# A change to a kernel

A Trainium2 kernel in Tile for eight cores. Each change is traced through the code before it is run; then its result is given, and at the end why.

## The inputs

From the reference program:

~~~python
D_MODEL = 1024
BATCH = 1
SEQ = 2048
DEPTH = 2
HEAD_DIM = 64
Q_HEADS = 8
KV_HEADS = 2
GROUP = Q_HEADS // KV_HEADS
ATTN_WIDTH = Q_HEADS * HEAD_DIM
KV_WIDTH = KV_HEADS * HEAD_DIM
WINDOW = 128
BLOCK = 128
POOL_WIDTH = D_MODEL - ATTN_WIDTH
POOL_WINDOWS = (2, 4, 8, 16)
POOL_GROUPS = len(POOL_WINDOWS)
POOL_GC = POOL_WIDTH // POOL_GROUPS
EVEN_IN = ATTN_WIDTH + 2 * KV_WIDTH + ATTN_WIDTH + POOL_WIDTH + POOL_WIDTH
EVEN_MIX = ATTN_WIDTH + POOL_WIDTH
CONV_WIDTH = D_MODEL
CONV_K = 31
ODD_IN = 3 * CONV_WIDTH
EPS = 1e-6
NEG = -1e30
N_EVEN = (DEPTH + 1) // 2
N_ODD = DEPTH // 2
kernel_name = "hybrid_swa_pool_conformer_sandwich"
_drawn_inputs = setup_float32
def setup_float32(seed: int = 0) -> dict:
    key = jax.random.key(0)
    ks = jax.random.split(key, 16)
    f32 = jnp.float32
    nrm = lambda k, shape, s: jax.random.normal(k, shape, f32) * s
    return {
        'x': nrm(ks[0], (BATCH, SEQ, D_MODEL), 1.0),
        'pre_norm': 1.0 + nrm(ks[1], (DEPTH, D_MODEL), 0.05),
        'post_norm': 1.0 + nrm(ks[2], (DEPTH, D_MODEL), 0.05),
        'a_w_in': nrm(ks[3], (N_EVEN, D_MODEL, EVEN_IN), D_MODEL ** -0.5),
        'a_sinks': nrm(ks[4], (N_EVEN, Q_HEADS), 0.5),
        'b_pool_w': nrm(ks[5], (N_EVEN, POOL_GROUPS, POOL_GC, POOL_GC), POOL_GC ** -0.5),
        'b_pool_scale': 1.0 + nrm(ks[6], (N_EVEN, POOL_WIDTH), 0.1),
        'ab_w_out': nrm(ks[7], (N_EVEN, EVEN_MIX, D_MODEL), EVEN_MIX ** -0.5),
        'c_w_in': nrm(ks[8], (N_ODD, D_MODEL, ODD_IN), D_MODEL ** -0.5),
        'c_dw_w': nrm(ks[9], (N_ODD, CONV_K, 1, CONV_WIDTH), CONV_K ** -0.5),
        'c_dw_b': nrm(ks[10], (N_ODD, CONV_WIDTH), 0.02),
        'c_ln_g': 1.0 + nrm(ks[11], (N_ODD, CONV_WIDTH), 0.05),
        'c_ln_b': nrm(ks[12], (N_ODD, CONV_WIDTH), 0.02),
        'c_w_out': nrm(ks[13], (N_ODD, CONV_WIDTH, D_MODEL), CONV_WIDTH ** -0.5),
    }
def setup_float32(seed=0):
    import zlib
    import numpy as np
    out = dict(_drawn_inputs(seed))
    spreads = {}
    factors = {'a_sinks': 4.598, 'c_ln_b': 4.863}
    for name, (base, spread) in spreads.items():
        noise = np.random.default_rng([zlib.crc32(name.encode()), seed]).standard_normal(out[name].shape)
        drawn = base * np.exp(spread * noise) if base else spread * noise
        out[name] = __import__('jax').numpy.asarray(drawn.astype(out[name].dtype))
    for name, factor in factors.items():
        out[name] = (out[name] * factor).astype(out[name].dtype)
    return out
def setup_inputs():
    return {k: jnp.asarray(v).astype(jnp.bfloat16) for k, v in setup_float32(0).items()}
~~~

## The kernel

This version passes the check below.

~~~python
import numpy as np
import ml_dtypes
import concourse.bass as bass
import concourse.tile as tile
from concourse import mybir
from concourse.libnrt import PhysicalAddress, logical_to_physical_core_id
from concourse.replica_groups import get_dma_mask_from_physical
BF = mybir.dt.bfloat16
F32 = mybir.dt.float32
AF = mybir.ActivationFunctionType
ALU = mybir.AluOpType
AX = mybir.AxisListType
D = 1024
EPS = 1e-6
NEG = -1e30
GROUPS = [list(range(8))]
def input_shard_spec():
    return {}
def _tables():
    bf = ml_dtypes.bfloat16
    ident = np.eye(128, dtype=np.float32)
    q = np.arange(128)[:, None]
    j = np.arange(128)[None, :]
    prev = (j > q)
    dist = np.where(prev, 128 + q - j, q - j).astype(np.float32)
    slopes = 2.0 ** (-8.0 * np.arange(1, 9) / 8)
    bias = np.stack([-s * dist for s in slopes], axis=1).reshape(128, 1024)
    lt = (q <= j).astype(np.float32)
    m32 = np.tile(np.eye(32, dtype=np.float32), (4, 1))
    ca = np.concatenate([ident, m32], axis=1)
    cb = np.concatenate([bias, np.tile(lt, (1, 4)), prev.astype(np.float32) * NEG], axis=1)
    pm = np.tile(prev, (1, 4)).astype(np.int16)
    percore = np.zeros((8, 128, 66), np.float32)
    for c in range(8):
        percore[c, :, 0] = 1.0 if c > 0 else 0.0
        percore[c, :, 1] = 0.0 if c > 0 else 1.0
        for g, w in enumerate((2, 4, 8, 16)):
            for t in range(16):
                cnt = min(w, t + 1) if c == 0 else w
                percore[c, :, 2 + g * 16 + t] = w / cnt
    return ca.astype(bf), cb.astype(bf), pm, percore
def kernel(tc, ins, outs):
    nc = tc.nc
    V, S, G, T = nc.vector, nc.scalar, nc.gpsimd, nc.tensor
    out = outs[0]
    ca_np, cb_np, pm_np, pc_np = _tables()
    ca_d = nc.inline_tensor(ca_np, "k_ca")
    cb_d = nc.inline_tensor(cb_np, "k_cb")
    pm_d = nc.inline_tensor(pm_np, "k_pm")
    pc_d = nc.inline_tensor(pc_np, "k_pc")
    NCB = cb_np.shape[1]
    x = ins["x"]
    pid = nc.partition_id()
    pidg = G.partition_id()
    from contextlib import ExitStack
    with ExitStack() as es:
        wp = es.enter_context(tc.sbuf_pool(name="wp", bufs=1))
        ps = es.enter_context(tc.psum_pool(name="ps", bufs=8))
        wk = es.enter_context(tc.sbuf_pool(name="wk", bufs=2))
        dp = es.enter_context(tc.tile_pool(name="dp", bufs=1, space=bass.MemoryType.DRAM))
        s0 = ExitStack()
        l0 = s0.enter_context(tc.sbuf_pool(name="l0", bufs=1))
        def bank(shape, dt=F32):
            return ps.tile(shape, dt, name="bank", tag="bank")
        wA = l0.tile([128, 8, 2304], BF, name="wA")
        wO = l0.tile([128, 8, D], BF, name="wO")
        xs = wp.tile([128, 3, D], BF, name="xs")
        ca = wp.tile([128, ca_np.shape[1]], BF, name="ca")
        nc.scalar.dma_start(out=ca[:], in_=ca_d[:, :])
        ident, m32 = ca[:, 0:128], ca[:, 128:160]
        rowsA = l0.tile([16, 128], BF, name="rowsA")
        nc.scalar.dma_start(out=rowsA[:], in_=ins["pre_norm"].rearrange("l (n p) -> (l n) p", p=128))
        for t in (2, 1):
            nc.sync.dma_start(out=xs[:, t, :], in_=x[0, bass.ds(pid * 256 + (t - 1) * 128, 128), :])
        nc.sync.dma_start(out=xs[:, 0, :], in_=x[0, bass.ds(((pid + 7) % 8) * 256 + 128, 128), :])
        aw = ins["a_w_in"][0].rearrange("(k p) n -> p k n", p=128)
        nc.sync.dma_start(out=wA[:, :, 512:768], in_=aw[:, :, 512:768])
        pc = wp.tile([128, 66], F32, name="pc")
        nc.sync.dma_start(out=pc[:], in_=pc_d[bass.ds(pid, 1), :, :].rearrange("o p f -> p (o f)"))
        dww = wp.tile([31, D], BF, name="dww")
        nc.sync.dma_start(out=dww[:], in_=ins["c_dw_w"][0, :, 0, :])
        cb = l0.tile([128, NCB], BF, name="cb")
        nc.sync.dma_start(out=cb[:], in_=cb_d[:, :])
        bias = cb[:, 0:1024].rearrange("p (h j) -> p h j", h=8)
        ltm = cb[:, 1024:1536]
        negp = cb[:, 1536:1664]
        pmk = l0.tile([128, 512], mybir.dt.int16, name="pmk")
        nc.sync.dma_start(out=pmk[:], in_=pm_d[:, :])
        nc.sync.dma_start(out=wA[:, :, 0:512], in_=aw[:, :, 0:512])
        sink = wp.tile([128, 8], BF, name="sink")
        nc.sync.dma_start(out=sink[:], in_=ins["a_sinks"][0:1, :].partition_broadcast(128))
        rowsB = l0.tile([28, 128], BF, name="rowsB")
        r0 = 0
        for src, n in ((ins["b_pool_scale"][0, :], 4), (ins["c_dw_b"][0, :], 8),
                       (ins["c_ln_g"][0, :], 8), (ins["c_ln_b"][0, :], 8)):
            nc.sync.dma_start(out=rowsB[r0:r0 + n, :], in_=src.rearrange("(n p) -> n p", p=128))
            r0 += n
        for lo, hi in ((1280, 1792), (768, 1280), (1792, 2304)):
            nc.sync.dma_start(out=wA[:, :, lo:hi], in_=aw[:, :, lo:hi])
        pw = l0.tile([128, 4, 128], BF, name="pw")
        nc.sync.dma_start(out=pw[:], in_=ins["b_pool_w"][0].rearrange("g c d -> c g d"))
        ow = ins["ab_w_out"][0]
        nc.sync.dma_start(out=wO[0:64, 0:4, :], in_=ow[0:256, :].rearrange("(k p) n -> p k n", p=64))
        nc.sync.dma_start(out=wO[64:128, 0:4, :], in_=ow[256:512, :].rearrange("(k p) n -> p k n", p=64))
        nc.sync.dma_start(out=wO[:, 4:8, :], in_=ow[512:1024, :].rearrange("(k p) n -> p k n", p=128))
        pgs = wp.tile([128, 2, D], BF, name="pgs")
        for l in range(2):
            nc.sync.dma_start(out=pgs[:, l, :], in_=ins["post_norm"][l:l + 1, :].partition_broadcast(128))
        wab = wp.tile([128, 8, 2048], BF, name="wab")
        wg = wp.tile([128, 8, 1024], BF, name="wg")
        cw = ins["c_w_in"][0].rearrange("(k p) n -> p k n", p=128)
        for lo in (1024, 0, 1536, 512):
            nc.sync.dma_start(out=wab[:, :, lo:lo + 512], in_=cw[:, :, lo:lo + 512])
        nc.sync.dma_start(out=wg[:], in_=cw[:, :, 2048:3072])
        junk = wp.tile([128, D], BF, name="junk")
        ones = wp.tile([128, 1], BF, name="ones")
        V.memset(ones[:], 1.0)
        onesf = wp.tile([128, 128], F32, name="onesf")
        V.memset(onesf[:], 1.0)
        dum = wp.tile([128, 1], F32, name="dum")
        onesb = wp.tile([128, 128], BF, name="onesb")
        V.memset(onesb[:], 1.0)
        nhalf = wp.tile([128, 4], F32, name="nhalf")
        G.memset(nhalf[:], -0.5)
        def rstd_of(r, ss, more=0.0):
            G.tensor_scalar(r, ss, more, EPS, ALU.add, ALU.add)
            G.tensor_tensor(r, r, nhalf[:, 0:1], ALU.pow)
        ms = es.enter_context(tc.manual_schedule(engines={mybir.EngineType.PE, mybir.EngineType.Activation,
                                                          mybir.EngineType.DVE, mybir.EngineType.Pool}))
        S.activation(dum[:], onesf[:, 0:1], AF.Exp)
        vpa = bank([128, 16], BF)
        T.transpose(vpa[:], rowsA[:], ident[0:16, 0:16])
        pre = wp.tile([128, 16], F32, name="pre")
        V.tensor_copy(pre[:], vpa[:])
        g0, g1 = pre[:, 0:8], pre[:, 8:16]
        def to_features(xn, gvec, dst, c0):
            tp = bank([128, 8, 128], BF)
            for k in range(8):
                T.transpose(tp[:, k, :], xn[:, k * 128:(k + 1) * 128], ident)
            V.tensor_tensor(dst[:, 0:5, c0:c0 + 128], tp[:, 0:5], gvec[:, 0:5].unsqueeze(2).broadcast_to([128, 5, 128]), ALU.mult)
            for k in range(5, 8):
                S.activation(dst[:, k, c0:c0 + 128], tp[:, k], AF.Copy, scale=gvec[:, k:k + 1])
        hT = l0.tile([128, 8, 384], BF, name="hT")
        ss0 = wp.tile([128, 3], F32, name="ss0")
        rs0 = wp.tile([128, 3], F32, name="rs0")
        xn0 = []
        S.activation(junk[:], xs[:, 2, :], AF.Square, scale=1.0 / 32, accum_out=ss0[:, 2:3])
        pooled = l0.tile([128, 4, 256], BF, name="pooled")
        V.tensor_tensor_reduce(pooled[:].rearrange("p g s -> p (g s)"), xs[:, 1, :], xs[:, 1, :], 1.0 / D, 0.0, ALU.mult, ALU.add, ss0[:, 1:2])
        S.activation(junk[:], xs[:, 0, :], AF.Square, scale=1.0 / 32, accum_out=ss0[:, 0:1])
        for t in (2, 1, 0):
            rstd_of(rs0[:, t:t + 1], ss0[:, t:t + 1])
            xn = wk.tile([128, D], BF, name="xn", tag="xn%d" % t, bufs=1)
            V.tensor_scalar(xn[:], xs[:, t, :], rs0[:, t:t + 1], None, ALU.mult)
            xn0.append(xn)
        for i, t in enumerate((2, 1, 0)):
            to_features(xn0[i], g0, hT, t * 128)
        def proj(ps_ap, w, rhs, c0, n):
            for k in range(8):
                T.matmul(ps_ap, w(k), rhs[:, k, c0:c0 + n], start=(k == 0), stop=(k == 7))
        def wcols(w, lo):
            return lambda k: w[:, k, lo:lo + 128]
        def proj_heads(ps_ap, lo, g):
            for k in range(8):
                for b in range(2):
                    c = lo + 256 * b + 64 * g
                    T.matmul(ps_ap[64 * b:64 * b + 64], wA[:, k, c:c + 64], hT[:, k, 128:384],
                             start=(k == 0), stop=(k == 7))
        vs = l0.tile([128, 3, 128], BF, name="vs")
        vp = bank([128, 3, 128])
        def vproj(t):
            for k in range(8):
                T.matmul(vp[:, t], hT[:, k, t * 128:(t + 1) * 128], wA[:, k, 640:768], start=(k == 0), stop=(k == 7))
        vproj(2)
        vproj(1)
        cW = wp.tile([128, 32, 8, 32], BF, name="cW")
        wT = l0.tile([128, 8, 32], BF, name="wT")
        wv = l0.tile([128, 8, 4, 8], BF, name="wv")
        def build_cw(ct):
            G.tensor_tensor(cW[:, ct * 4:ct * 4 + 4].rearrange("p g i c -> p (g i) c"),
                            m32.unsqueeze(1).broadcast_to([128, 32, 32]),
                            wv[:, ct].rearrange("p g i -> p (g i)").unsqueeze(2).broadcast_to([128, 32, 32]), ALU.mult)
        wtp = bank([128, 8, 32], BF)
        for ct in range(8):
            T.transpose(wtp[:, ct, 0:31], dww[:, ct * 128:(ct + 1) * 128], ident[0:31, 0:31])
        V.memset(wT[:], 0.0)
        V.tensor_scalar(wT[:, :, 0:31], wtp[:, :, 0:31], 0.5, None, ALU.mult)
        wvp = bank([128, 4, 8, 8])
        for gq in range(4):
            for j in range(4):
                T.matmul(wvp[32 * j:32 * j + 32, gq], ident[:, 32 * gq:32 * gq + 32], wT[:, :, 8 * j:8 * j + 8],
                         start=True, stop=True)
        V.tensor_copy(wv[:], wvp[:].rearrange("p g c i -> p c g i"))
        for ct in range(5):
            build_cw(ct)
        qT = l0.tile([128, 4, 256], BF, name="qT")
        kT = l0.tile([128, 384], BF, name="kT")
        kp = bank([128, 384])
        proj(kp[:], wcols(wA, 512), hT, 0, 384)
        S.copy(kT[:], kp[:])
        vproj(0)
        V.tensor_scalar(vs[:, 0], vp[:, 0], pc[:, 0:1], None, ALU.mult)
        V.tensor_copy(vs[:, 1:3], vp[:, 1:3])
        vd = l0.tile([128, 2, 128], BF, name="vd")
        G.tensor_tensor(vd[:], vs[:, 1:3], vs[:, 0:2], ALU.subtract)
        for gp in range(2):
            qp = bank([128, 2, 256])
            for e in range(2):
                proj_heads(qp[:, e], 0, 2 * gp + e)
            if gp == 0:
                S.mul(qT[:, 0:2], qp[:], 0.125)
            else:
                V.tensor_scalar(qT[:, 2:4], qp[:], 0.125, None, ALU.mult)
        vpb = bank([128, 28], BF)
        T.transpose(vpb[:], rowsB[:], ident[0:28, 0:28])
        vec = wp.tile([128, 28], F32, name="vec")
        V.tensor_copy(vec[:], vpb[:])
        psc, dwb, lng, lnb = vec[:, 0:4], vec[:, 4:12], vec[:, 12:20], vec[:, 20:28]
        nsink = wp.tile([128, 8], F32, name="nsink")
        V.tensor_scalar(nsink[:], sink[:], -1.0, None, ALU.mult)
        bias0 = l0.tile([128, 8, 128], BF, name="bias0")
        V.scalar_tensor_tensor(bias0[:], negp.unsqueeze(1).broadcast_to([128, 8, 128]), pc[:, 1:2],
                               bias, ALU.mult, ALU.add)
        def score_mm(qb):
            bk = [[bank([128, 4, 128]), bank([128, 4, 128])] for kv in range(2)]
            for g in range(4):
                for n in range(2):
                    for kv in range(2):
                        r = slice(64 * kv, 64 * kv + 64)
                        c0 = 128 + qb * 128 - 128 * n
                        T.matmul(bk[kv][n][:, g], qT[r, g, qb * 128:qb * 128 + 128], kT[r, c0:c0 + 128], start=True, stop=True)
            return bk
        Ps = [l0.tile([128, 8, 128], BF, name="P%d" % i) for i in range(2)]
        def sm_pv(bk, kv):
            pv = wk.tile([128, 4, 128], F32, name="pv", tag="ptmp1")
            S.copy(pv[:], bk[kv][1][:])
            return pv
        def sm_max(qb, kv, bk, pv):
            cur = bk[kv][0]
            mrg = wk.tile([128, 4, 128], F32, name="mrg", tag="ptmp0")
            V.copy_predicated(cur[:], pmk[:].rearrange("p (g j) -> p g j", g=4), pv[:])
            nm = wk.tile([128, 4], F32, name="nm", tag="nm")
            for g in range(4):
                h = 4 * kv + g
                V.tensor_tensor_reduce(mrg[:, g], cur[:, g], bias0[:, h] if qb == 0 else bias[:, h], -1.0,
                                       nsink[:, h:h + 1], ALU.add, ALU.min, nm[:, g:g + 1])
            es_ = wk.tile([128, 4], F32, name="es", tag="es")
            V.tensor_tensor(es_[:], nm[:], nsink[:, 4 * kv:4 * kv + 4], ALU.subtract)
            return mrg, nm, es_
        def sm_exp(qb, kv, st_):
            mrg, nm, es_ = st_
            sm = wk.tile([128, 4], F32, name="sm", tag="sm")
            for g in range(4):
                S.activation(Ps[qb][:, 4 * kv + g], mrg[:, g], AF.Exp, scale=-1.0, bias=nm[:, g:g + 1], accum_out=sm[:, g:g + 1])
            S.activation(es_[:], es_[:], AF.Exp)
            return sm
        def sm_norm(qb, kv, st_, sm):
            es_ = st_[2]
            P = Ps[qb][:, 4 * kv:4 * kv + 4]
            V.tensor_tensor(sm[:], sm[:], es_[:], ALU.add)
            V.reciprocal(sm[:], sm[:])
            for g in range(4):
                V.tensor_scalar(P[:, g], P[:, g], sm[:, g:g + 1], None, ALU.mult)
        us = l0.tile([128, 4, 272], F32, name="us")
        sga = l0.tile([128, 4, 256], BF, name="sga")
        sgb = l0.tile([128, 4, 256], BF, name="sgb")
        mixT = l0.tile([128, 8, 256], BF, name="mixT")
        psum = l0.tile([128, 4, 272], F32, name="psum")
        def u_mm(g):
            up = bank([128, 272])
            proj(up[:], wcols(wA, 1280 + 128 * g), hT, 112, 272)
            return up
        pl = []
        def pool_fin(g):
            cur, w = pl[g]
            V.scalar_tensor_tensor(pooled[:, g], cur[:, 16:272], 1.0 / w, us[:, g, 16:272], ALU.mult, ALU.subtract)
        def pool_sum(g):
            G.tensor_scalar(us[:, g, 0:16], us[:, g, 0:16], pc[:, 0:1], None, ALU.mult)
            cur, w = us[:, g], 1
            for step in range(g + 1):
                nx = psum[:, g] if step == g else wk.tile([128, 272], F32, name="pl", tag="pl%d" % (step % 2), bufs=1)
                lo = 2 * w - 1
                G.tensor_tensor(nx[:, lo:272], cur[:, lo:272], cur[:, lo - w:272 - w], ALU.add)
                cur, w = nx, 2 * w
            G.tensor_tensor(cur[:, 16:32], cur[:, 16:32], pc[:, 2 + 16 * g:18 + 16 * g], ALU.mult)
            pl.append((cur, w))
        def gate_pair(lo, i, heads):
            gp = bank([128, 2, 256])
            for e in range(2):
                if heads:
                    proj_heads(gp[:, e], lo, 2 * i + e)
                else:
                    proj(gp[:, e], wcols(wA, lo + 128 * (2 * i + e)), hT, 128, 256)
            return gp
        def gate_ev(gp, dst, i):
            S.activation(dst[:, 2 * i:2 * i + 2], gp[:], AF.Silu)
        b1 = score_mm(1)
        pv = [sm_pv(b1, 0), sm_pv(b1, 1)]
        up = [u_mm(0), u_mm(1)]
        s10 = sm_max(1, 0, b1, pv[0])
        S.copy(us[:, 0], up[0][:])
        e10 = sm_exp(1, 0, s10)
        S.copy(us[:, 1], up[1][:])
        s11 = sm_max(1, 1, b1, pv[1])
        pool_sum(0)
        pool_sum(1)
        b0 = score_mm(0)
        p00 = sm_pv(b0, 0)
        e11 = sm_exp(1, 1, s11)
        up = [u_mm(2), u_mm(3)]
        sm_norm(1, 0, s10, e10)
        s00 = sm_max(0, 0, b0, p00)
        p01 = sm_pv(b0, 1)
        S.copy(us[:, 2], up[0][:])
        S.copy(us[:, 3], up[1][:])
        pool_sum(2)
        pool_sum(3)
        for ct in range(5, 8):
            build_cw(ct)
        e00 = sm_exp(0, 0, s00)
        sm_norm(1, 1, s11, e11)
        s01 = sm_max(0, 1, b0, p01)
        gb0 = gate_pair(1792, 0, False)
        def att_tr(qb, kv):
            tp = bank([128, 4, 128], BF)
            for g in range(4):
                T.transpose(tp[:, g], Ps[qb][:, 4 * kv + g], ident)
            pa_ = wk.tile([128, 512], BF, name="pta", tag="pta")
            S.copy(pa_[:], tp[:].rearrange("p g j -> p (g j)"))
            pc_ = wk.tile([128, 512], BF, name="ptc", tag="ptc")
            V.tensor_tensor(pc_[:], pa_[:], ltm, ALU.mult)
            return pa_, pc_
        def att_pv(qb, pts):
            ya = bank([128, 4, 128])
            for n, w in ((0, vs[:, qb]), (1, vd[:, qb])):
                for kv in range(2):
                    yr = ya[64 * kv:64 * kv + 64].rearrange("p g j -> p (g j)")
                    T.matmul(yr, w[:, 64 * kv:64 * kv + 64], pts[kv][n][:], start=(n == 0), stop=(n == 1))
            return ya
        def att_mix(qb, ya):
            V.tensor_tensor(mixT[:, 0:4, qb * 128:(qb + 1) * 128], ya[:], sga[:, :, qb * 128:(qb + 1) * 128], ALU.mult)
        gb1 = bank([128, 2, 256])
        proj(gb1[:, 0], wcols(wA, 1792 + 256), hT, 128, 256)
        t1 = [att_tr(1, 0), att_tr(1, 1)]
        proj(gb1[:, 1], wcols(wA, 1792 + 384), hT, 128, 256)
        e01 = sm_exp(0, 1, s01)
        S.activation(dum[:], onesf[:, 0:1], AF.Silu)
        sm_norm(0, 0, s00, e00)
        gate_ev(gb0, sgb, 0)
        gate_ev(gb1, sgb, 1)
        ga0 = gate_pair(768, 0, True)
        pool_fin(0)
        pool_fin(1)
        sm_norm(0, 1, s01, e01)
        ya1 = att_pv(1, t1)
        ga1 = gate_pair(768, 1, True)
        gate_ev(ga0, sga, 0)
        pool_fin(2)
        pool_fin(3)
        for g in range(4):
            yp = bank([128, 256])
            T.matmul(yp[:], pw[:, g], pooled[:, g], start=True, stop=True)
            V.scalar_tensor_tensor(mixT[:, 4 + g], yp[:], psc[:, g:g + 1], sgb[:, g], ALU.mult, ALU.mult)
        gate_ev(ga1, sga, 1)
        att_mix(1, ya1)
        t0 = [att_tr(0, 0), att_tr(0, 1)]
        def out_mm(lhs, t, w, split=()):
            yp = [bank([128, 512]), bank([128, 512])]
            first = [k for k in range(8) if k not in split]
            for ks in (first, list(split)):
                for n in range(2):
                    for k in ks:
                        T.matmul(yp[n][:], lhs[:, k, t * 128:(t + 1) * 128], w[:, k, n * 512:(n + 1) * 512],
                                 start=(k == first[0]), stop=(k == (list(split) or first)[-1]))
            return yp
        def post(l, yp, resid, dst):
            sq = wk.tile([128, 4], F32, name="sq", tag="sq")
            tmp = [None, None]
            for n in range(2):
                S.activation(junk[:, 0:512], yp[n][:], AF.Square, scale=1.0 / 32, accum_out=sq[:, n:n + 1])
                tmp[n] = wk.tile([128, 512], F32, name="ptmp", tag="ptmp%d" % n)
                V.tensor_tensor(tmp[n][:], yp[n][:], pgs[:, l, n * 512:(n + 1) * 512], ALU.mult)
            rstd_of(sq[:, 3:4], sq[:, 0:1], sq[:, 1:2])
            yield
            for n in range(2):
                V.scalar_tensor_tensor(dst[:, n * 512:(n + 1) * 512], tmp[n][:], sq[:, 3:4],
                                       resid[:, n * 512:(n + 1) * 512], ALU.mult, ALU.add)
        x1 = wp.tile([128, 2, D], F32, name="x1")
        h1T = wp.tile([128, 8, 256], BF, name="h1T")
        ss1 = wp.tile([128, 2, 4], F32, name="ss1")
        def boundary(t, yp):
            yield from post(0, yp, xs[:, t + 1], x1[:, t])
            q = ss1[:, t]
            for n in range(2):
                S.activation(junk[:, 0:512], x1[:, t, n * 512:(n + 1) * 512], AF.Square, scale=1.0 / 32,
                             accum_out=q[:, n:n + 1])
            rstd_of(q[:, 3:4], q[:, 0:1], q[:, 1:2])
            yield
            xn = wk.tile([128, D], BF, name="xn", tag="xn%d" % t, bufs=1)
            V.tensor_scalar(xn[:, 0:512], x1[:, t, 0:512], q[:, 3:4], None, ALU.mult)
            S.activation(xn[:, 512:1024], x1[:, t, 512:1024], AF.Copy, scale=q[:, 3:4])
            yield
            to_features(xn, g1, h1T, t * 128)
        bB = boundary(1, out_mm(mixT, 1, wO, (0, 1, 2, 3)))
        next(bB)
        att_mix(0, att_pv(0, t0))
        next(bB)
        bA = boundary(0, out_mm(mixT, 0, wO))
        next(bB)
        for _ in bB:
            pass
        s0.close()
        l1 = es.enter_context(tc.sbuf_pool(name="l1", bufs=1, reuse_waits="tile"))
        wD = l1.tile([128, 8, D], BF, name="wD")
        nc.sync.dma_start(out=wD[:], in_=ins["c_w_out"][0].rearrange("(k p) n -> p k n", p=128))
        glu = l1.tile([128, 8, 296], BF, name="glu")
        G.memset(glu[:, :, 288:296], 0.0)
        def ab(ct, c0, n):
            bk = bank([128, 2, n])
            proj(bk[:, 0], wcols(wab, 1024 + 128 * ct), h1T, c0, n)
            proj(bk[:, 1], wcols(wab, 128 * ct), h1T, c0, n)
            th = wk.tile([128, n], BF, name="th", tag="th")
            S.activation(th[:], bk[:, 0], AF.Tanh, scale=0.5)
            V.scalar_tensor_tensor(glu[:, ct, 32 + c0:32 + c0 + n], th[:], 1.0, bk[:, 1], ALU.add, ALU.mult)
        next(bA)
        ab(0, 128, 128)
        next(bA)
        ab(1, 128, 128)
        ab(2, 128, 128)
        next(bA)
        for ct in range(3, 8):
            ab(ct, 128, 128)
        for _ in bA:
            pass
        snd = l1.tile([128, 8, 32], BF, name="snd")
        G.tensor_copy(snd[:], glu[:, :, 256:288])
        rcv = l1.tile([128, 8, 8, 32], BF, name="rcv")
        with tc.collective(replica_groups=GROUPS, shared_outs=[rcv[:]], sems=1) as cc:
            inc = cc.remote_dma_broadcast_einops(rcv[:].rearrange("p r c s -> p r (c s)"), snd[:].rearrange("p c s -> p (c s)"),
                                                 remote_sem=cc.sems[0], repeat="R p f -> S p R f")
            cc.wait_inc(cc.sems[0], inc, acquire=[rcv[:]])
        G.tensor_scalar(glu[:, :, 0:32], rcv[:, bass.ds((pidg + 7) % 8, 1)].rearrange("p o c s -> p (o c) s"), pc[:, 0:1], None, ALU.mult)
        gd = dp.tile([D, 296], BF, name="gd")
        G4 = l1.tile([128, 32, 264], BF, name="G4")
        gdr = gd[:].rearrange("(t g c) s -> c t g s", t=4, g=8)
        for cp in range(4):
            ab(2 * cp, 0, 128)
            ab(2 * cp + 1, 0, 128)
            G.dma_start(out=gd[cp * 256:(cp + 1) * 256, :].rearrange("(t p) s -> p t s", p=128),
                        in_=glu[:, 2 * cp:2 * cp + 2, :])
            for j in range(4):
                nc.sync.dma_start(out=G4[32 * j:32 * j + 32, cp * 8:cp * 8 + 8, 0:263],
                                  in_=gdr[:, cp, :, 8 * j + 2:8 * j + 265])
        evs = [l1.tile([128, 8, D], BF, name="evA")[:],
               wab[:, 0:4, :].rearrange("p k n -> p (k n)").rearrange("p (r f) -> p r f", r=8)]
        cc = es.enter_context(tc.collective(replica_groups=GROUPS, shared_outs=evs, sems=6))
        sg = l1.tile([128, 8, 256], BF, name="sg")
        def gate(ct):
            gp = bank([128, 256])
            proj(gp[:], wcols(wg, 128 * ct), h1T, 0, 256)
            S.activation(sg[:, ct], gp[:], AF.Silu)
        cf = l1.tile([128, 8, 256], BF, name="cf")
        csq = l1.tile([128, 8, 256], BF, name="csq")
        def conv(ct):
            cp = bank([128, 256])
            for i in range(8):
                for gq in range(4):
                    T.matmul(cp[32 * gq:32 * gq + 32, :], cW[:, ct * 4 + gq, i, :], G4[:, ct * 4 + gq, i:i + 256],
                             start=(i == 0), stop=(i == 7))
            V.tensor_scalar(cf[:, ct], cp[:], dwb[:, ct:ct + 1], None, ALU.add)
            S.activation(csq[:, ct], cp[:], AF.Square, bias=dwb[:, ct:ct + 1])
        st = bank([128, 4])
        def stats(ct):
            for t in range(2):
                for n, src in enumerate((cf, csq)):
                    T.matmul(st[:, 2 * t + n:2 * t + n + 1], src[:, ct, t * 128:(t + 1) * 128], ones[:],
                             start=(ct == 0 and t == 0 and n == 0), stop=(ct == 7 and t == 1 and n == 1))
        for ct in range(2):
            gate(ct)
        for ct in range(8):
            conv(ct)
            if ct > 1:
                stats(ct - 2)
        stats(6)
        gate(2)
        stats(7)
        stv = st[:].rearrange("p (t n) -> p n t", n=2)
        mu = wp.tile([128, 2], F32, name="mu")
        V.tensor_scalar(mu[:], stv[:, 0], 1.0 / D, None, ALU.mult)
        mu2 = wp.tile([128, 2], F32, name="mu2")
        V.tensor_tensor(mu2[:], mu[:], mu[:], ALU.mult)
        var = wp.tile([128, 2], F32, name="var")
        V.scalar_tensor_tensor(var[:], stv[:, 1], 1.0 / D, mu2[:], ALU.mult, ALU.subtract)
        rl = wp.tile([128, 2], F32, name="rl")
        G.tensor_scalar(rl[:], var[:], 0.0, EPS, ALU.max, ALU.add)
        G.tensor_tensor(rl[:], rl[:], nhalf[:, 0:2], ALU.pow)
        nmr = wp.tile([128, 2], F32, name="nmr")
        V.scalar_tensor_tensor(nmr[:], mu[:], -1.0, rl[:], ALU.mult, ALU.mult)
        for ct in range(3, 6):
            gate(ct)
        RB = l1.tile([128, 2, 256], BF, name="RB")
        rbp = bank([128, 2, 256])
        for n, src in enumerate((rl, nmr)):
            for t in range(2):
                dg = wk.tile([128, 128], BF, name="dg", tag="dg")
                V.tensor_scalar(dg[:], ident, src[:, t:t + 1], None, ALU.mult)
                T.matmul(rbp[:, n, t * 128:(t + 1) * 128], onesb[:], dg[:], start=True, stop=True)
        V.tensor_copy(RB[:], rbp[:])
        gate(6)
        gate(7)
        yT = l1.tile([128, 8, 256], BF, name="yT")
        obs = [l1.tile([128, D], BF, name="ob%d" % t) for t in range(2)]
        orr = out[0].rearrange("(r t p) d -> p t r d", t=2, p=128)
        RG = ((1, 2, 3), (4, 5), (6, 7))
        def send(t, sems):
            for arm in tc.SwitchCoreId([mybir.EngineType.Pool], n=256):
                me = arm.logical % 8
                def phys(r):
                    return logical_to_physical_core_id(arm.logical - me + r, arm.node_id_4)
                def mask(r):
                    return get_dma_mask_from_physical(phys(r), phys(0))
                if me == 0:
                    cc.wait_entry_barrier(synchronizes=[evs[t]])
                    for sem, rs in zip(sems, RG):
                        cc.wait_inc(sem, sum(bin(mask(r)).count("1") for r in rs),
                                    acquire=[evs[t][:, rs[0]:rs[-1] + 1]])
                else:
                    dst = PhysicalAddress.from_phys(phys(0), node_id=arm.node_id_4)
                    sem = next(sm for sm, rs in zip(sems, RG) if me in rs)
                    cc.remote_dma(evs[t][:, me], obs[t][:], remote_sem=sem, pid=dst.pnc, routing_id=dst.rid,
                                  dma_engine_mask=mask(me))
        def y_of(ct):
            z = wk.tile([128, 256], BF, name="z", tag="z")
            V.tensor_tensor(z[:], cf[:, ct], RB[:, 0], ALU.mult)
            V.tensor_tensor(z[:], z[:], RB[:, 1], ALU.add)
            S.activation(z[:], z[:], AF.Silu, bias=lnb[:, ct:ct + 1], scale=lng[:, ct:ct + 1])
            return z
        z = [y_of(0), y_of(1)]
        ypB = [bank([128, 512]), bank([128, 512])]
        for ct in range(8):
            V.tensor_tensor(yT[:, ct], z[ct][:], sg[:, ct], ALU.mult)
            if ct + 2 < 8:
                z.append(y_of(ct + 2))
            for n in range(2):
                T.matmul(ypB[n][:], yT[:, ct, 128:256], wD[:, ct, n * 512:(n + 1) * 512], start=(ct == 0), stop=(ct == 7))
        pB = post(1, ypB, x1[:, 1], obs[1])
        next(pB)
        ypA = out_mm(yT, 0, wD)
        for _ in pB:
            pass
        send(1, cc.sems[0:3])
        for _ in post(1, ypA, x1[:, 0], obs[0]):
            pass
        send(0, cc.sems[3:6])
        with tc.If(pid == 0):
            def store(t, rs):
                nc.sync.dma_start(out=orr[:, t, rs[0]:rs[-1] + 1], in_=evs[t][:, rs[0]:rs[-1] + 1])
            nc.sync.dma_start(out=orr[:, 1, 0], in_=obs[1][:])
            store(1, RG[0])
            store(1, RG[1])
            nc.sync.dma_start(out=orr[:, 0, 0], in_=obs[0][:])
            store(1, RG[2])
            for rs in RG:
                store(0, rs)
~~~

## The check

Each version is built for the chip and then run in the instruction-level simulator with its race detector on. The run must end, and the outputs must be finite and agree with the reference within bounds. A version can fail by a data race, a semaphore race, a deadlock, NaN or inf, wrong values, a read of memory that it has not written, or a refusal by the build. The simulator fills memory that was never written with NaN and refuses most reads of bytes that still belong to an earlier tile. Tile gives a tile its slot at its first write; tiles of one tag take their slots in the order in which the code first writes them, while other ready work may be reordered; a deadlock over slots is found when the kernel is built.

## Change 1, to the kernel above

~~~diff
--- before.py
+++ after.py
@@ -137,7 +137,8 @@
             tp = bank([128, 8, 128], BF)
             for k in range(8):
                 T.transpose(tp[:, k, :], xn[:, k * 128:(k + 1) * 128], ident)
-            V.tensor_tensor(dst[:, 0:5, c0:c0 + 128], tp[:, 0:5], gvec[:, 0:5].unsqueeze(2).broadcast_to([128, 5, 128]), ALU.mult)
+            for k, m in ((0, 2), (2, 5)):
+                V.tensor_tensor(dst[:, k:m, c0:c0 + 128], tp[:, k:m], gvec[:, k:m].unsqueeze(2).broadcast_to([128, m - k, 128]), ALU.mult)
             for k in range(5, 8):
                 S.activation(dst[:, k, c0:c0 + 128], tp[:, k], AF.Copy, scale=gvec[:, k:k + 1])
         hT = l0.tile([128, 8, 384], BF, name="hT")
@@ -155,16 +156,17 @@
             xn0.append(xn)
         for i, t in enumerate((2, 1, 0)):
             to_features(xn0[i], g0, hT, t * 128)
+        KORD = (0, 1, 5, 2, 3, 4, 6, 7)
         def proj(ps_ap, w, rhs, c0, n):
-            for k in range(8):
+            for k in KORD:
                 T.matmul(ps_ap, w(k), rhs[:, k, c0:c0 + n], start=(k == 0), stop=(k == 7))
         def wcols(w, lo):
             return lambda k: w[:, k, lo:lo + 128]
-        def proj_heads(ps_ap, lo, g):
+        def proj_heads(ps_ap, lo, g, c0=128, n=256):
             for k in range(8):
                 for b in range(2):
                     c = lo + 256 * b + 64 * g
-                    T.matmul(ps_ap[64 * b:64 * b + 64], wA[:, k, c:c + 64], hT[:, k, 128:384],
+                    T.matmul(ps_ap[64 * b:64 * b + 64], wA[:, k, c:c + 64], hT[:, k, c0:c0 + n],
                              start=(k == 0), stop=(k == 7))
         vs = l0.tile([128, 3, 128], BF, name="vs")
         vp = bank([128, 3, 128])
@@ -284,14 +286,18 @@
                 cur, w = nx, 2 * w
             G.tensor_tensor(cur[:, 16:32], cur[:, 16:32], pc[:, 2 + 16 * g:18 + 16 * g], ALU.mult)
             pl.append((cur, w))
-        def gate_pair(lo, i, heads):
+        def gate_pair(lo, i):
             gp = bank([128, 2, 256])
             for e in range(2):
-                if heads:
-                    proj_heads(gp[:, e], lo, 2 * i + e)
-                else:
-                    proj(gp[:, e], wcols(wA, lo + 128 * (2 * i + e)), hT, 128, 256)
+                proj(gp[:, e], wcols(wA, lo + 128 * (2 * i + e)), hT, 128, 256)
             return gp
+        def ga_tile(t):
+            gp = bank([128, 4, 128])
+            for g in range(4):
+                proj_heads(gp[:, g], 768, g, 128 + 128 * t, 128)
+            return gp
+        def ga_ev(gp, t):
+            S.activation(sga[:, :, 128 * t:128 * t + 128], gp[:], AF.Silu)
         def gate_ev(gp, dst, i):
             S.activation(dst[:, 2 * i:2 * i + 2], gp[:], AF.Silu)
         b1 = score_mm(1)
@@ -320,7 +326,7 @@
         e00 = sm_exp(0, 0, s00)
         sm_norm(1, 1, s11, e11)
         s01 = sm_max(0, 1, b0, p01)
-        gb0 = gate_pair(1792, 0, False)
+        gb0 = gate_pair(1792, 0)
         def att_tr(qb, kv):
             tp = bank([128, 4, 128], BF)
             for g in range(4):
@@ -348,31 +354,28 @@
         sm_norm(0, 0, s00, e00)
         gate_ev(gb0, sgb, 0)
         gate_ev(gb1, sgb, 1)
-        ga0 = gate_pair(768, 0, True)
         pool_fin(0)
         pool_fin(1)
         sm_norm(0, 1, s01, e01)
         ya1 = att_pv(1, t1)
-        ga1 = gate_pair(768, 1, True)
-        gate_ev(ga0, sga, 0)
+        gaB = ga_tile(1)
+        ga_ev(gaB, 1)
         pool_fin(2)
         pool_fin(3)
+        t0 = [att_tr(0, 0), att_tr(0, 1)]
         for g in range(4):
             yp = bank([128, 256])
             T.matmul(yp[:], pw[:, g], pooled[:, g], start=True, stop=True)
             V.scalar_tensor_tensor(mixT[:, 4 + g], yp[:], psc[:, g:g + 1], sgb[:, g], ALU.mult, ALU.mult)
-        gate_ev(ga1, sga, 1)
-        att_mix(1, ya1)
-        t0 = [att_tr(0, 0), att_tr(0, 1)]
-        def out_mm(lhs, t, w, split=()):
-            yp = [bank([128, 512]), bank([128, 512])]
-            first = [k for k in range(8) if k not in split]
-            for ks in (first, list(split)):
-                for n in range(2):
-                    for k in ks:
-                        T.matmul(yp[n][:], lhs[:, k, t * 128:(t + 1) * 128], w[:, k, n * 512:(n + 1) * 512],
-                                 start=(k == first[0]), stop=(k == (list(split) or first)[-1]))
-            return yp
+            if g == 1:
+                att_mix(1, ya1)
+        def out_part(yp, lhs, t, w, ks, first, last):
+            for n in range(2):
+                for k in ks:
+                    T.matmul(yp[n][:], lhs[:, k, t * 128:(t + 1) * 128], w[:, k, n * 512:(n + 1) * 512],
+                             start=(first and k == ks[0]), stop=(last and k == ks[-1]))
+        def banks2():
+            return [bank([128, 512]), bank([128, 512])]
         def post(l, yp, resid, dst):
             sq = wk.tile([128, 4], F32, name="sq", tag="sq")
             tmp = [None, None]
@@ -401,11 +404,21 @@
             S.activation(xn[:, 512:1024], x1[:, t, 512:1024], AF.Copy, scale=q[:, 3:4])
             yield
             to_features(xn, g1, h1T, t * 128)
-        bB = boundary(1, out_mm(mixT, 1, wO, (0, 1, 2, 3)))
+        LO, HI = (0, 1, 2, 3), (4, 5, 6, 7)
+        ypB = banks2()
+        out_part(ypB, mixT, 1, wO, HI, True, False)
+        ya0 = att_pv(0, t0)
+        out_part(ypB, mixT, 1, wO, LO, False, True)
+        bB = boundary(1, ypB)
         next(bB)
-        att_mix(0, att_pv(0, t0))
+        gaA = ga_tile(0)
+        ga_ev(gaA, 0)
+        ypA = banks2()
+        out_part(ypA, mixT, 0, wO, HI, True, False)
+        att_mix(0, ya0)
         next(bB)
-        bA = boundary(0, out_mm(mixT, 0, wO))
+        out_part(ypA, mixT, 0, wO, LO, False, True)
+        bA = boundary(0, ypA)
         next(bB)
         for _ in bB:
             pass
@@ -428,10 +441,11 @@
         ab(1, 128, 128)
         ab(2, 128, 128)
         next(bA)
-        for ct in range(3, 8):
+        for ct in range(3, 7):
             ab(ct, 128, 128)
         for _ in bA:
             pass
+        ab(7, 128, 128)
         snd = l1.tile([128, 8, 32], BF, name="snd")
         G.tensor_copy(snd[:], glu[:, :, 256:288])
         rcv = l1.tile([128, 8, 8, 32], BF, name="rcv")
@@ -455,10 +469,11 @@
                wab[:, 0:4, :].rearrange("p k n -> p (k n)").rearrange("p (r f) -> p r f", r=8)]
         cc = es.enter_context(tc.collective(replica_groups=GROUPS, shared_outs=evs, sems=6))
         sg = l1.tile([128, 8, 256], BF, name="sg")
-        def gate(ct):
-            gp = bank([128, 256])
-            proj(gp[:], wcols(wg, 128 * ct), h1T, 0, 256)
-            S.activation(sg[:, ct], gp[:], AF.Silu)
+        def gate(h, t):
+            gp = bank([128, 4, 128])
+            for e in range(4):
+                proj(gp[:, e], wcols(wg, 128 * (4 * h + e)), h1T, 128 * t, 128)
+            S.activation(sg[:, 4 * h:4 * h + 4, 128 * t:128 * t + 128], gp[:], AF.Silu)
         cf = l1.tile([128, 8, 256], BF, name="cf")
         csq = l1.tile([128, 8, 256], BF, name="csq")
         def conv(ct):
@@ -475,15 +490,14 @@
                 for n, src in enumerate((cf, csq)):
                     T.matmul(st[:, 2 * t + n:2 * t + n + 1], src[:, ct, t * 128:(t + 1) * 128], ones[:],
                              start=(ct == 0 and t == 0 and n == 0), stop=(ct == 7 and t == 1 and n == 1))
-        for ct in range(2):
-            gate(ct)
+        gate(0, 0)
         for ct in range(8):
             conv(ct)
             if ct > 1:
                 stats(ct - 2)
         stats(6)
-        gate(2)
         stats(7)
+        gate(0, 1)
         stv = st[:].rearrange("p (t n) -> p n t", n=2)
         mu = wp.tile([128, 2], F32, name="mu")
         V.tensor_scalar(mu[:], stv[:, 0], 1.0 / D, None, ALU.mult)
@@ -496,18 +510,16 @@
         G.tensor_tensor(rl[:], rl[:], nhalf[:, 0:2], ALU.pow)
         nmr = wp.tile([128, 2], F32, name="nmr")
         V.scalar_tensor_tensor(nmr[:], mu[:], -1.0, rl[:], ALU.mult, ALU.mult)
-        for ct in range(3, 6):
-            gate(ct)
         RB = l1.tile([128, 2, 256], BF, name="RB")
         rbp = bank([128, 2, 256])
-        for n, src in enumerate((rl, nmr)):
-            for t in range(2):
+        for t in (1, 0):
+            for n, src in enumerate((rl, nmr)):
                 dg = wk.tile([128, 128], BF, name="dg", tag="dg")
                 V.tensor_scalar(dg[:], ident, src[:, t:t + 1], None, ALU.mult)
                 T.matmul(rbp[:, n, t * 128:(t + 1) * 128], onesb[:], dg[:], start=True, stop=True)
-        V.tensor_copy(RB[:], rbp[:])
-        gate(6)
-        gate(7)
+            if t == 1:
+                V.tensor_copy(RB[:, :, 128:256], rbp[:, :, 128:256])
+        gate(1, 1)
         yT = l1.tile([128, 8, 256], BF, name="yT")
         obs = [l1.tile([128, D], BF, name="ob%d" % t) for t in range(2)]
         orr = out[0].rearrange("(r t p) d -> p t r d", t=2, p=128)
@@ -529,25 +541,45 @@
                     sem = next(sm for sm, rs in zip(sems, RG) if me in rs)
                     cc.remote_dma(evs[t][:, me], obs[t][:], remote_sem=sem, pid=dst.pnc, routing_id=dst.rid,
                                   dma_engine_mask=mask(me))
-        def y_of(ct):
-            z = wk.tile([128, 256], BF, name="z", tag="z")
-            V.tensor_tensor(z[:], cf[:, ct], RB[:, 0], ALU.mult)
-            V.tensor_tensor(z[:], z[:], RB[:, 1], ALU.add)
-            S.activation(z[:], z[:], AF.Silu, bias=lnb[:, ct:ct + 1], scale=lng[:, ct:ct + 1])
-            return z
-        z = [y_of(0), y_of(1)]
-        ypB = [bank([128, 512]), bank([128, 512])]
-        for ct in range(8):
-            V.tensor_tensor(yT[:, ct], z[ct][:], sg[:, ct], ALU.mult)
-            if ct + 2 < 8:
-                z.append(y_of(ct + 2))
-            for n in range(2):
-                T.matmul(ypB[n][:], yT[:, ct, 128:256], wD[:, ct, n * 512:(n + 1) * 512], start=(ct == 0), stop=(ct == 7))
+        zs = {}
+        def z_of(t, h):
+            c, q4 = slice(128 * t, 128 * t + 128), slice(4 * h, 4 * h + 4)
+            z = wk.tile([128, 512], BF, name="z", tag=("pta", "ptc")[h])[:].rearrange("p (c s) -> p c s", c=4)
+            V.tensor_tensor(z, cf[:, q4, c], RB[:, 0:1, c].broadcast_to([128, 4, 128]), ALU.mult)
+            V.tensor_tensor(z, z, RB[:, 1:2, c].broadcast_to([128, 4, 128]), ALU.add)
+            zs[t, h] = z
+        def z_silu(t, h):
+            for e in range(4):
+                ct = 4 * h + e
+                S.activation(zs[t, h][:, e], zs[t, h][:, e], AF.Silu, bias=lnb[:, ct:ct + 1], scale=lng[:, ct:ct + 1])
+        def y_mul(t, h, e, n):
+            c, q = slice(128 * t, 128 * t + 128), slice(4 * h + e, 4 * h + e + n)
+            V.tensor_tensor(yT[:, q, c], zs[t, h][:, e:e + n], sg[:, q, c], ALU.mult)
+        z_of(1, 0)
+        z_silu(1, 0)
+        z_of(1, 1)
+        z_silu(1, 1)
+        V.tensor_copy(RB[:, :, 0:128], rbp[:, :, 0:128])
+        ypB = banks2()
+        for h in range(2):
+            for e in (0, 2):
+                y_mul(1, h, e, 2)
+                for ct in (4 * h + e, 4 * h + e + 1):
+                    for n in range(2):
+                        T.matmul(ypB[n][:], yT[:, ct, 128:256], wD[:, ct, n * 512:(n + 1) * 512], start=(ct == 0), stop=(ct == 7))
+            z_of(0, h)
+        gate(1, 0)
+        z_silu(0, 0)
+        y_mul(0, 0, 0, 4)
         pB = post(1, ypB, x1[:, 1], obs[1])
         next(pB)
-        ypA = out_mm(yT, 0, wD)
+        z_silu(0, 1)
         for _ in pB:
             pass
+        y_mul(0, 1, 0, 4)
+        ypA = banks2()
+        out_part(ypA, yT, 0, wD, LO, True, False)
+        out_part(ypA, yT, 0, wD, HI, False, True)
         send(1, cc.sems[0:3])
         for _ in post(1, ypA, x1[:, 0], obs[0]):
             pass
~~~

### Trace

1. Hunks in order.
 - `to_features`: one DVE op on features 0:5 becomes two, (0,2) and (2,5), on `tp` and `dst`.
 - `KORD` reorders k in `proj`; `proj_heads` gains `c0`, `n`.
 - `gate_pair` loses `heads`; `ga_tile`/`ga_ev` are new: a bank [128,4,128] and `sga` by token half.
 - Attention tail: `ga0`/`ga1` become `gaB`, then `t0` moves ahead of the pool matmuls, and `att_mix(1, ya1)` sits inside their loop.
 - `out_mm` becomes `out_part` and `banks2`, with HI and LO split around other work.
 - `ab(7, 128, 128)` moves behind the end of `bA`.
 - `gate(h, t)` covers four features of one token half; its call places move.
 - `RB`/`rbp`: t order (1, 0), two copies.
 - `y_of` becomes `z_of`/`z_silu`/`y_mul`, using tags pta and ptc; the output projections are rearranged.

2. `to_features`. k,m = (0,2): `dst[:, 0:2]`, `tp[:, 0:2]`, gvec 2 wide, broadcast [128,2,128]. (2,5): 3 wide. Features 5, 6, 7 stay with ScalarE. The union is 0..7. Both engines read one bank, as a bank-level hazard; Tile orders any same-bank pair of engines within a tensor. Closed.

3. `KORD = (0, 1, 5, 2, 3, 4, 6, 7)` with `start=(k == 0), stop=(k == 7)`. Is the start still the first issued and every k present? 0 is first, 7 is last, eight distinct values. Each matmul takes `w(k)` and `rhs[:, k]` with the same k, so the sum is the same. `proj_heads` still runs range(8). The Q call uses the defaults 128 and 256, giving the old slice 128:384.

4. `ga_tile(1)`: g=0 writes `gp[0:64, 0]` and `gp[64:128, 0]` interleaved over k, with rhs `hT[:, k, 256:384]`; g=3 the last. Two groups are open in one bank: does a start clear the other's bits? The Trainium skill (PSUM) says that the first matmul of a group clears the bits of the bank only over the 32-partition quadrants it writes; b=0 covers quadrants 0 and 1, b=1 covers 2 and 3. Group g+1 starts after g has stopped, and a clear leaves data. The tile is 4*128*4 = 2048 bytes, one bank. `ga_ev(gp, 1)` writes `sga[:, :, 128:256]` and t=0 writes 0:128; `att_mix(qb)` reads the same halves. The head order g in `gp[:, g]` matches the old 2*i+e.

5. Attention tail. Does `t0` reuse pta/ptc slots too early? Each tag has two slots, holding `t1`'s two tiles, whose last readers are in `att_pv(1, t1)`. That is emitted before `att_tr(0, 0)`, so the slot waits point backwards. `Ps[0]` is normalised by `sm_norm(0, 1, ...)`, earlier still. `att_mix(1, ya1)` needs `ya1` and `sga` half 1, both emitted before. `mixT[:, 4+g]` needs `sgb` (gate_ev) and `pooled`, whose `pool_fin(2)` and `pool_fin(3)` precede the loop.

6. `out_part` flags. ypB: HI with first=True starts at k=4, each bank n; last=False, so no stop. LO with first=False has no start and stops at k=3. Per bank: one start, eight products, one stop. Between them `att_pv(0, t0)` starts groups in `ya0`. Could that clear ypB's bits? `ya0` is a different live tile, and two live tiles never share a bank. ypA: HI, then no PE work from `next(bB)` (second segment is DVE, ACT, Pool only), then LO. The final ypA: LO starts at k=0, HI stops at k=7.
 Operand order: ypB LO reads `mixT[:, 0:4, 128:256]`, written by `att_mix(1)` in the loop. ypA LO reads 0:128 from `att_mix(0, ya0)`, emitted just before and behind `ga_ev(gaA, 0)`. All readers follow their writers.

7. Bank slots: can a first write need a slot freed only by a later instruction? Tiles live in emission order: at the pool loop `ya1` plus one `yp` (`gaB`, both `tp` already evicted). At `ya0`: ypB 2 + 1 = 3. `next(bB)` consumes ypB entirely (Square and the `pgs` multiply, both before the first yield). Then `ya0`, `gaA`, ypA: 4. After `att_mix(0)` ypA 2 plus the `tp` of `bB`. During `ab(0..2)`, ypA 2 at most plus `bk`, and the first `next(bA)` consumes them. The peak is far below 8 and all releases lie behind. With each engine in emission order, no cycle arises.

8. Does `s0.close()` come too early? `wA` and `hT` are last read by `ga_tile(0)`, `wO` and `mixT` by ypA LO, `sga` by `att_mix(0)`; all emitted before the close. `bA` is created before but runs after: it uses `xs`, `pgs`, `x1`, `junk`, `g1`, `h1T`, all in wp or wk. `G.memset(glu...)` may wait on l0 tiles, none of whose readers sits behind it.

9. `ab(7, 128, 128)`: reads `h1T` 128:256, ready from `bB`; writes `glu[:, 7, 160:288]`. The `G.tensor_copy(snd[:], glu[:, :, 256:288])` still follows it. ct 3..6 in the loop plus 7 make all eight.

10. `gate`: calls (0,0), (0,1), (1,1), (1,0); the four quarters of `sg` once each. Readers: `y_mul(1,0,..)` after (0,1); `y_mul(1,1,..)` after (1,1); `y_mul(0,0,0,4)` after (0,0); `y_mul(0,1,0,4)` after (1,0). One bank, sequential groups. `st` is open across conv in its own bank, as before its reads; `stats(7)` stops it.

11. `rbp`: V makes dg (rl,1), dg (nmr,1), copies columns 128:256, then makes dg for t=0. Does PE write the bank while V reads it? The t=0 matmuls read a dg that V writes after the copy, and Tile serialises a same-bank PE/DVE pair. One DVE instruction following another is not itself a completion guarantee, but the bank tracking places the wait. The t=0 starts clear bits, not data, and each group is a single matmul. The second copy, `RB[:, :, 0:128]`, precedes `z_of(0, 0)` in the emission, and its matmuls are earlier. Both halves of `RB` are written before their reads.

12. `z_of`: tile [128,512] bf16 has the shape and size of the pta and ptc tiles. pta takes (1,0) then (0,0); ptc (1,1) then (0,1). Only two per tag, so none of these waits for another; older ones ended at `att_pv(0, t0)`. `cf[:, q4, c]` is [128,4,128]; `RB[:, 0:1, c]` [128,1,128] broadcasts over 4. All SBUF operands start at partition 0. In `z_silu`, e=0..3 takes ct = 4h+e for bias and scale, matching the slice.

13. ypB loop: h=0,e=0 writes yT 0:2 and uses ct 0, 1; h=0,e=2 uses 2, 3; h=1 ends at 6, 7. Start at ct 0, stop at ct 7. The `yT` half 0: `y_mul(0,0,0,4)` and `y_mul(0,1,0,4)` cover 0..7 before ypA. `z_silu(0, 1)` comes before its `y_mul`. Names: `out_mm`, `ga0`, `ga1`, `y_of` have no callers left; rebinding `ypA`/`ypB` is harmless since `bA` and `bB` are exhausted. `obs[1]` is finished before `send(1, ...)`; semaphore counts are untouched.

14. Weighing: the riskiest new access is the mid-bank read of `rbp` between the two token halves; it closes by the t=0 `dg` written behind the copy and the same-bank ordering. Next is the split accumulation of ypA and ypB, closed by the one start on HI and separate banks. No fault was found. The forecast is a pass; what remains is an unseen builder refusal.

Verdict before the run: it passes the check (chance of passing: 88 in 100).

### Result

The version passed the check.

## Why change 1 passed

A near version was refused by the build:

~~~text
ValueError: Not enough space for pool "l0" with 93.25 kb per partition, max_allocated=0 in MemoryType.SB. There was 90.53125 kb per partition left
Pool allocated at kernel.py:73
~~~

From that version to this one:

~~~diff
--- before.py
+++ after.py
@@ -517,5 +517,5 @@
                 dg = wk.tile([128, 128], BF, name="dg", tag="dg")
                 V.tensor_scalar(dg[:], ident, src[:, t:t + 1], None, ALU.mult)
-                T.matmul(rbp[:, n, t * 128:(t + 1) * 128], onesb[:], dg[:], start=(t == 1 and n == 0), stop=(t == 0 and n == 1))
+                T.matmul(rbp[:, n, t * 128:(t + 1) * 128], onesb[:], dg[:], start=True, stop=True)
             if t == 1:
                 V.tensor_copy(RB[:, :, 128:256], rbp[:, :, 128:256])
@@ -545,7 +545,7 @@
         def z_of(t, h):
             c, q4 = slice(128 * t, 128 * t + 128), slice(4 * h, 4 * h + 4)
-            z = wk.tile([128, 4, 128], BF, name="z", tag="z%d" % h)
-            V.tensor_tensor(z[:], cf[:, q4, c], RB[:, 0:1, c].broadcast_to([128, 4, 128]), ALU.mult)
-            V.tensor_tensor(z[:], z[:], RB[:, 1:2, c].broadcast_to([128, 4, 128]), ALU.add)
+            z = wk.tile([128, 512], BF, name="z", tag=("pta", "ptc")[h])[:].rearrange("p (c s) -> p c s", c=4)
+            V.tensor_tensor(z, cf[:, q4, c], RB[:, 0:1, c].broadcast_to([128, 4, 128]), ALU.mult)
+            V.tensor_tensor(z, z, RB[:, 1:2, c].broadcast_to([128, 4, 128]), ALU.add)
             zs[t, h] = z
         def z_silu(t, h):
~~~

The nearest break was space. The near version gave `z` its own tags, `tag="z%d" % h`, in `wk`, which has `bufs=2`. A [128, 4, 128] bf16 tile takes 1024 bytes per partition, so two tags with two slots take 4096 bytes. The build then refused pool `l0`: 93.25 kb wanted, 90.53125 kb left, short by 2.71875 kb. `wk` and `wp` share SBUF with `l0`, so growth in `wk` shrinks what `l0` can have.

In this version `tag=("pta", "ptc")[h]` puts `z` on tags that already hold [128, 512] bf16 tiles, the same 1024 bytes, so those 4 KiB vanish; 90.53125 + 4 = 94.53125 kb covers 93.25 with 1.28125 kb spare. That sum rests on the message and the printed shapes. The rule, that tiles of one tag share `bufs` slots, is Tile's.

The reuse is safe in time: the last readers of the old pta and ptc tiles are the matmuls of `att_pv(0, t0)`, long before `z_of(1, 0)`, and each tag then takes only two `z` tiles for two slots.

The same diff also changed the flags on the `rbp` matmuls. The message does not concern them; what the old flags would have done was not run.

On a chip. No chip run of this version is shown, and a pass in the simulator leaves that open.

The trace in hindsight. The forecast was right. Step 12 touches the deciding line: the `z` tile has "the shape and size of the pta and ptc tiles", and two per tag fit two slots. It used the equal size only to argue slot timing and formed no SBUF sum, so the margin of 1.28125 kb went unseen; step 14 left "an unseen builder refusal" open, and the pass settles it.

Step 14 is not false: it names two closings for "the mid-bank read of `rbp`". The same-bank wait, which Tile places between two engines on one bank, closes the read by itself. So does "the t=0 `dg` written behind the copy": DVE's emission order is, as step 11 says, not itself a completion guarantee, but the t=0 matmul waits for that `dg`, a later DVE instruction than the copy. No step of the trace was shown false.

To carry over. When a change adds a tile in a pool whose neighbours nearly fill SBUF, multiply its bytes by `bufs` for each new tag, and if it borrows an old tag instead, check size and the old tiles' last readers.
